# A change to a kernel

A Trainium2 kernel in raw Bass. Each change is traced through the code before it is run; then its result is given, and at the end why.

## The inputs

From the reference program:

~~~python
D_MODEL = 2048
BATCH = 1
SEQ = 512
DEPTH = 1
CTX_LEN = 256
GRID_W = 64
D_MIX = D_MODEL
D_GDN = D_MIX // 2
D_RWKV = D_MIX - D_GDN
GDN_HEAD = 128
GDN_HEADS = D_GDN // GDN_HEAD
RWKV_HEAD = 64
RWKV_HEADS = D_RWKV // RWKV_HEAD
CONV_K = 5
CHUNK = 64
LORA_W = 96
LORA_A = 96
EPS = 1e-6
GN_EPS = 64e-5
GDN_COLS = 4 * D_GDN + 4 * GDN_HEADS
RWKV_SHIFT_COLS = 3 * D_RWKV + 2 * LORA_W + 2 * LORA_A
RWKV_COLS = RWKV_SHIFT_COLS + D_RWKV
IN_COLS = GDN_COLS + RWKV_COLS
_first_inputs = first_inputs
_narrow_inputs = first_inputs
D_MIX_2 = D_MODEL
HEAD_DIM = 64
D_ATTN = D_MIX_2 // 2
D_CONV = D_MIX_2 - D_ATTN
N_Q_HEADS = D_ATTN // HEAD_DIM
N_KV_HEADS = 4
GQA_GROUP = N_Q_HEADS // N_KV_HEADS
D_KV = N_KV_HEADS * HEAD_DIM
WINDOW = 128
BLOCK = 128
CONV_WIDTH = 31
CONV_GROUPS = D_CONV // HEAD_DIM
N_BUCKETS = 32
MAX_DISTANCE = 128
LN_EPS = 1e-5
ALPHA = (2.0 * DEPTH) ** 0.25
BETA = (8.0 * DEPTH) ** -0.25
D_IN = sum(SPLIT_SIZES)
_first_inputs_2 = second_inputs
def setup_inputs(seed=0):
    out = dict(first_inputs(seed))
    for name, value in second_inputs(seed + 1).items():
        if name != "x":
            out[name + "_2"] = value
    return out
def setup_inputs(seed=0):
    import zlib
    import numpy as np
    out = dict(_drawn_inputs(seed))
    spreads = {}
    factors = {'sinks_2': 2.88, 'conv_b_2': 8.0}
    for name, (base, spread) in spreads.items():
        noise = np.random.default_rng([zlib.crc32(name.encode()), seed]).standard_normal(out[name].shape)
        drawn = base * np.exp(spread * noise) if base else spread * noise
        out[name] = jnp.asarray(drawn.astype(out[name].dtype))
    for name, factor in factors.items():
        out[name] = (out[name] * factor).astype(out[name].dtype)
    return out
~~~

## The kernel

This version passes the check below. Parts that the changes do not touch are left out, as marked.

~~~python
import math
from contextlib import ExitStack
import concourse.bass as bass
from concourse import mybir
F32 = mybir.dt.float32
F32R = mybir.dt.float32r
ALU = mybir.AluOpType
ACT = mybir.ActivationFunctionType
AX_X = mybir.AxisListType.X
P = 128
D = 2048
KT = D // P
LAT, CTX = 512, 256
TOK = LAT + CTX
GH = 8
PAIRS = 8
# ... lines 17 to 20 left out
UN = 6
# ... lines 22 to 37 left out
def program(nc, io, out):
    ctx = ExitStack()
    with ctx:
        def sb(name, shape, dtype=F32, scope=ctx):
            return scope.enter_context(nc.sbuf_tensor(name, shape, dtype))
        def pb(name, shape):
            return ctx.enter_context(nc.psum_tensor(name, shape, F32))
        def sem(name):
            return ctx.enter_context(nc.semaphore(name))
# ... lines 47 to 49 left out
        gate = sb("gate", [P, KT])
        gc = sb("gc", [P, GH, 6, UN])
        RP = sb("RP", [P, PAIRS, R_NPAR])
        mod2 = sb("mod2", [P, 48])
        csk = sb("csk", [P, 3 * KT])
# ... lines 55 to 57 left out
        first, work = ctx.enter_context(ExitStack()), ctx.enter_context(ExitStack())
        hT = mixers.enter_context(nc.sbuf_tensor("hT", [P, KT, TOK], F32, side="right"))
        ring = sb("ring", [P, RING, HK, P], scope=first)
        arena = sb("arena", [P, io["arena"]], scope=first)
# ... lines 62 to 66 left out
        C = io["cst_at"]
        ident = cst[:, C["ident"]:C["ident"] + P]
        ones = cst[:, C["ones"]:C["ones"] + P]
# ... lines 70 to 77 left out
        def pr(name, n=1, k=0):
            return par[:, Q[name] + k:Q[name] + k + n]
        gate_rows = nc.dram_tensor("gate_rows", [3, 2, GH, GT], F32, kind="Internal").ap()
# ... lines 81 to 83 left out
        ydram = nc.dram_tensor("ydram", [16, P, LAT], F32, kind="Internal").ap()
# ... lines 85 to 87 left out
        at = [0]
        def carve(*shape):
            n = 1
            for s in shape:
                n *= s
            v = env["arena"][:, at[0]:at[0] + n]
            at[0] += n
            assert at[0] <= env["arena"].shape[1], at[0]
            if len(shape) == 1:
                return v
            names = "abcd"[:len(shape)]
            return v.rearrange("p (" + " ".join(names) + ") -> p " + " ".join(names),
                               **{k: s for k, s in zip(names[1:], shape[1:])})
        S = {}
# ... lines 102 to 104 left out
        ga_d = nc.dram_tensor("ga_d", [GH, P, 3 * TOK + LAT], F32, kind="Internal").ap()
        gv_d = nc.dram_tensor("gv_d", [GH, P, TOK], F32, kind="Internal").ap()
        gs_d = nc.dram_tensor("gs_d", [GH, P, GS_N], F32, kind="Internal").ap()
        nr_d = nc.dram_tensor("nr_d", [GH, 10, P], F32, kind="Internal").ap()
        rk_d = nc.dram_tensor("rk_d", [PAIRS, 2, 3, P, 2, UN, 64], F32, kind="Internal").ap()
        rx_d = nc.dram_tensor("rx_d", [PAIRS, 2, P, 2, UN, 64], F32, kind="Internal").ap()
        rv_d = nc.dram_tensor("rv_d", [PAIRS, 2, P, 2, UN, 64], F32, kind="Internal").ap()
        re_d = nc.dram_tensor("re_d", [PAIRS, 2, P, 2, UN], F32, kind="Internal").ap()
        rb_d = nc.dram_tensor("rb_d", [PAIRS, P, LAT], F32, kind="Internal").ap()
        rz_d = nc.dram_tensor("rz_d", [PAIRS, P, LAT], F32, kind="Internal").ap()
# ... lines 115 to 122 left out
                env["arena"] = sb("arena_b", [P, GATES], scope=gates_work)
# ... lines 124 to 129 left out
                env["arena"] = sb("arena_p", [P, WORK], scope=halves_of_h)
            if prefixes == "rg":
                halves_of_h.close()
                env["arena"] = sb("arena_r", [P, CORE], scope=work)
# ... lines 134 to 140 left out
                env["arena"] = sb("arena2", [P, io["arena"] - KT * LAT - 4 * HK * P])
# ... lines 142 to 147 left out
def phase_mod(nc, e):
    io, hT, par, cst, gate, mod2, carve, pr = (e[k] for k in ("io", "hT", "par", "cst", "gate", "mod2", "carve", "pr"))
    S, pj, xu, tp8, ones, ident, rows = (e[k] for k in ("S", "pj", "xu", "tp8", "ones", "ident", "rows"))
# ... lines 151 to 272 left out
            dve.tensor_tensor(mod[:], modc[:, 0:32, 0:2], pr("b_ada", 64).rearrange("p (n s) -> p n s", s=2), ALU.add).then_inc(S["a_d"], 1)
# ... lines 274 to 285 left out
def phase_gates(nc, e):
    io, hT, carve, S, pj, rows = (e[k] for k in ("io", "hT", "carve", "S", "pj", "rows"))
# ... lines 288 to 307 left out
    with nc.Block() as block:
# ... lines 309 to 356 left out
        def _(dve):
# ... lines 358 to 383 left out
            for d in range(2):
                first = 15 if d else 0
# ... lines 386 to 428 left out
def delta_core(nc, e, free):
    io, S, xu, tp, pjl, pjc, ident, ones, lmask, incl, pr = (
# ... lines 431 to 437 left out
        at, view = [0], free[name]
        def carve(*shape):
            n = 1
            for s in shape:
                n *= s
            at[0] += n
            assert at[0] <= view.shape[1], (name, at[0], view.shape[1])
            return shaped(view[:, at[0] - n:at[0]], *shape) if len(shape) > 1 else view[:, at[0] - n:at[0]]
        return carve
    soon, carve, last = carver("soon"), carver("then"), carver("last")
    A = soon(3 * TOK + LAT)
    k_a, KB, q_a = A[:, 0:TOK], shaped(A[:, TOK:3 * TOK], 2, TOK), A[:, 3 * TOK:3 * TOK + LAT]
    G = shaped(free["G"], 2, TOK)
    ET = shaped(free["ET"], 2, UN, P)
# ... lines 452 to 455 left out
    T = carve(2, UN, P)
# ... lines 457 to 459 left out
    KL = [carve(2, UN, P) for _ in range(2)]
# ... lines 461 to 471 left out
    gate, mod2, acc = e["gate"], e["mod2"], e["arena"][:, CORE - 16 * 512:].rearrange("p (g c) -> p g c", c=512)
    shares = pjc[:, 0:64]
    NT, NX = 8, 6
    def size(l):
        return 8 << l
    def delta_sync(sp):
        def load_a(a):
            if a:
                sp.wait_ge(S["g_mt"], a)
                sp.wait_ge(S["g_d"], a)
            sp.dma_start(A, ga_d[a]).then_inc(S["g_la"], 16)
            for d in range(2):
                sp.dma_start(G[:, d, 0:LAT], gate_rows[0, d, a, 0:LAT].partition_broadcast(P)).then_inc(S["g_lg"], 16)
                sp.dma_start(G[:, d, LAT:TOK], gate_rows[0, d, a, GC:GT].partition_broadcast(P)).then_inc(S["g_lg"], 16)
# ... lines 486 to 531 left out
    def delta_tensor(pe):
# ... lines 533 to 579 left out
        def norm(m, n):
            if n == 1:
                pe.wait_ge(S["g_sq"], m + 1)
                pe.matmul(ss, ones, sq, start=True, stop=True).then_inc(S["g_ss"], 1)
# ... lines 584 to 590 left out
        def scan(m):
# ... lines 592 to 594 left out
            for j in range(UN):
# ... lines 596 to 603 left out
                for d in range(2):
                    u = G_ORDER[d][j]
                    if j == 0:
                        pe.wait_ge(S["g_tt"], m * NT + NT - 1 + d)
# ... lines 608 to 616 left out
                if j >= 2:
                    if j > 2:
                        pe.wait_ge(S["g_o"], m * 8 + 2 * (j - 2))
                    elif m:
# ... lines 621 to 627 left out
        def rest(heads_out):
            for n in range(18):
                start(1, n)
# ... lines 631 to 644 stand in the diff
        def start(a, n):
            if n == 0:
                act.wait_ge(S["g_d"], a + 1)
                act.activation(ET[:], ET[:], ACT.Relu, scale=-1.0).then_inc(S["g_e"], 1)
                act.wait_ge(S["g_e"], 2 * a + 1)
                act.activation(ET[:], ET[:], ACT.Exp, scale=-1.0)
                act.activation(tail[a % 3][:], tail[a % 3][:], ACT.Exp).then_inc(S["g_e"], 1)
        def invert(b, n):
            if n in G_TURN:
                l = G_TURN.index(n)
                s = size(l)
                for d in range(2):
                    act.wait_ge(S["g_tr"], b * NT + l * 2 + d + 1)
                    o, i = (halves(TT[b % 2][:, d], s, 1 - d), halves(tp[:, d], s, 1 - d)) if l else (T[:, d], tp[:, d])
                    act.activation(o, i, ACT.Copy).then_inc(S["g_tt"], 1)
        def norm(m, n):
# ... lines 661 to 663 left out
            elif n == 2:
# ... lines 665 to 683 left out
        def rest(heads_out):
# ... lines 685 to 690 left out
            act.wait_ge(S["r_st"], 1 + 16 * PAIRS)
# ... lines 692 to 697 left out
    def delta_vector(dve):
# ... lines 699 to 738 left out
        def invert(b, n):
# ... lines 740 to 758 left out
            elif n in (G_VALUES, G_KEYS):
                w = n - G_VALUES
                dve.wait_ge(S["g_vk"], 2 * b + w + 1)
                for d in range(2):
                    dst, c = (KL[b % 2][:, d], tail[b % 3][:, d]) if w else (bV[b % 2][:, d], gc[:, b, 2 + d])
# ... lines 764 to 817 left out
        def rest(heads_out):
            dve.memset(eps[:], 1e-6).then_inc(S["g_v0"], 1)
            for n in range(18):
                if n in OUT_DVE:
                    heads_out(OUT_DVE.index(n))
                invert(0, n) if n < 3 else None
                start(1, n)
# ... lines 825 to 837 stand in the diff
def stream(sp, e, src, half, tiles, start=0):
    ring, w_loaded, w_used = e["ring"], e["w_loaded"], e["w_used"]
    with sp.Fori(start, tiles // 2) as i:
# ... lines 841 to 845 left out
def split_weights(pool, e, done, loaded, first, halves_n):
    S, ring, w_loaded, w_used = (e[k] for k in ("S", "ring", "w_loaded", "w_used"))
    hi, lo = e["parts"]
    one = e["ones"][:, 0:1].to_broadcast([P, HK * P])
    with pool.Fori(0, halves_n // RING) as i:
        for s in range(RING):
# ... lines 852 to 854 left out
            pool.wait_ge(S[done], DONE + first + i * RING + s - 1)
            pool.tensor_tensor(h, w, one, ALU.mult).then_inc(S[done + "h"], 1)
            pool.wait_ge(S[done + "h"], first + i * RING + s + 1)
            pool.tensor_tensor(l, w, h.bitcast(F32), ALU.subtract).then_inc(w_used, 1)
def column_tile(pe, e, done, lat, ready, each=None):
    S, high, low, w_used = (e[k] for k in ("S", "high", "low", "w_used"))
    w_high, w_low = e["parts"]
    for hf in range(2):
        pe.wait_ge(w_used, ready + hf)
        wh, wl = w_high[:, hf], w_low[:, hf]
        for k in range(HK):
# ... lines 866 to 869 left out
            ah, al = high[:, kk], low[:, kk]
            pe.matmul(lat, wh[:, c], ah, start=kk == 0, stop=False)
            pe.matmul(lat, wh[:, c], al, start=False, stop=False)
# ... lines 873 to 884 stand in the diff
        eng.dma_start(e["lb_d"][:, g].rearrange("u (i j) -> i u j", j=16),
                      LT[s].rearrange("p d u t -> p (d u) t")[:, :, at:at + 16]).then_inc(S[q + "_h1"], 16)
def blocks_in(sp, e, S, q, a, LBr, LB):
    sp.wait_ge(S[q + "_h1"], 128 * a + 128)
    for d, dst in enumerate((LBr[0:48], LB[64:112])):
        sp.dma_start(dst, e["lb_d"][6 * d:6 * d + 6].rearrange("u g c -> (u g) c")).then_inc(S[q + "_h2"], 16)
# ... lines 891 to 905 left out
def begin_blocks(dve, S, q, a, ZB, first):
    if not first:
# ... lines 908 to 934 left out
def half_tile(pe, e, lat, ctxp, s, hf):
    high, low, wh, wl = (e[k] for k in ("high", "low", "wh", "wl"))
    for k in range(HK):
        kk = hf * HK + k
        for n, (w, a) in enumerate(((wh, high), (wh, low), (wl, high))):
            first, final = kk == 0 and n == 0, kk == KT - 1 and n == 2
# ... lines 941 to 945 left out
    S = e["S"]
# ... lines 947 to 951 left out
    S = e["S"]
# ... lines 953 to 968 left out
def phase_proj(nc, e):
    io, carve, S, pj, xu, tp8, blk, istk, rst, RP, pr = (
        e[k] for k in ("io", "carve", "S", "pj", "xu", "tp8", "blk", "istk", "rst", "RP", "pr"))
    C, cst, unused = (e[k] for k in ("C", "cst", "unused"))
    rk_d, rx_d, rv_d, re_d, rb_d, rz_d = (e[k] for k in ("rk_d", "rx_d", "rv_d", "re_d", "rb_d", "rz_d"))
# ... lines 974 to 1002 left out
    gate_rows, nr_d, ga_d, gv_d, gs_d, ones, ident = (
# ... lines 1004 to 1018 left out
    with nc.Block() as block:
# ... lines 1020 to 1140 left out
                    half_tile(pe, e, lats[b][:, 0:LAT], ctxs[b][:, 0:CTX] if ctx else None, 2 * b + hf, hf).then_inc(S["p_done"], 1)
# ... lines 1142 to 1218 left out
        def _(act):
# ... lines 1220 to 1229 left out
            def scaled(h, j):
                src, dst = raws[j], mixed[j]
# ... lines 1232 to 1406 left out
        def _(dve):
# ... lines 1408 to 1437 left out
                dve.tensor_tensor(sg, cs, sg, ALU.subtract).then_inc(S["p_cs"], 1)
# ... lines 1439 to 1453 left out
                dve.tensor_tensor(gi[:, 0:LAT], r, gi[:, 0:LAT], ALU.mult).then_inc(S["p_x"], 1)
# ... lines 1455 to 1529 left out
                dve.scalar_tensor_tensor(kds, r, prm(i, R_RK), kds, ALU.mult, ALU.mult).then_inc(S["p_rk"], 1)
# ... lines 1531 to 1536 left out
                dve.tensor_tensor(kds, v[:, 0:LAT], up[0][:, 0:LAT], ALU.mult).then_inc(S["p_bv"], 1)
# ... lines 1538 to 1547 left out
            dve.memset(eps[:], 1e-6).then_inc(S["p_v0"], 1)
            dve.memset(VX[:], 0.0).then_inc(S["p_v0"], 1)
# ... lines 1550 to 1562 left out
            for j in range(4):
                x = (raw_k, raw_v)[j % 2]
                weights(2 * j + 4)
                dve.wait_ge(S["p_ev"], j + 1)
                link(dve.tensor_scalar(lora[part, j], x[part], lc[part, j, 0:1], None, ALU.mult))
                shift(dve, lora[:, j], x, lc[:, j], 6, part)
                shift(dve, lora[:, j], x, lc[:, j], 4, part).then_inc(S["p_mix"], 1)
# ... lines 1570 to 1575 left out
            mixes(0, 1, "p_kr")
            weights(16)
            mixes(0, 2, "p_mv")
# ... lines 1579 to 1583 left out
            dve.wait_ge(S["p_mix"], 4)
            dve.wait_ge(S["p_split"], 2 * TILES)
OUT_DVE, OUT_ACT, OUT_AT = (0, 2, 4, 9), (0, 2, 4, 11), 7
def phase_rwkv(nc, e):
    io, carve, S, pj, xu, tp8, istk, RP = (
        e[k] for k in ("io", "carve", "S", "pj", "xu", "tp8", "istk", "RP"))
    rk_d, rx_d, rv_d, re_d, rb_d, rz_d, ydram, unused = (
# ... lines 1591 to 1600 stand in the diff
    RX, MB, MC = ([carve(2, NL[hh], 64) for hh in range(2)] for _ in range(3))
    eg = [carve(2, UN) for _ in range(2)]
    Xs = carve(2, UN, 32)
    e["at"][0] = max(e["at"][0], at_set + 19800)
    at_out = e["at"][0]
    Oc, osq = carve(8, 64), carve(8, 64)
# ... lines 1607 to 1615 stand in the diff
    incl64, strict64 = (bmask[:, 12 + q * 128:140 + q * 128].rearrange("p (d t) -> p d t", d=2) for q in range(2))
    rp = carve(R_NPAR)
    mean, rstd = carve(8), carve(8)
    eps = carve(1)
    arena = e["arena"]
    free = dict(Z=Z, LBr=LBr, LB=LB, ZBr=ZBr, ZB=ZB, tm=tm, bmask=bmask[:, 0:8], soon=soon, G=G, LT=delta_LT, ET=ET,
                then=arena[:, at_set:at_out], last=arena[:, at_out:at_kept])
    delta_sync, delta_tensor, delta_scalar, delta_vector = delta_core(nc, e, free)
    csk, acc = e["csk"], e["arena"][:, CORE - 16 * 512:].rearrange("p (g c) -> p g c", c=512)
# ... lines 1625 to 1629 left out
    HEADS = (slice(0, 64), slice(64, 128))
    MERGE = 3
    NT, NX = 2 * MERGE, 2 * MERGE - 2
# ... lines 1633 to 1637 left out
    def slot(hh, j, d):
        return r_slots(d, hh).index(chunk(hh, j, d))
    def lmask64(level, d):
        at = 12 + 2 * 2 * 64 + ((level - 4) * 2 + d) * 32
        return bmask[:, at:at + 32]
    def load_set(eng, a, there):
        i, hh = a // 2, a % 2
        eng.dma_start(RX[hh][:].rearrange("p d u t -> p d (u t)"), rx_d[i, hh, :, :, 0:NL[hh]].rearrange("p d u t -> p d (u t)")).then_inc(there, 16)
        eng.dma_start(KX[hh][:].rearrange("p d u t -> p (d u t)"), rk_d[i, hh, 0].rearrange("p d u t -> p (d u t)")).then_inc(there, 16)
        eng.dma_start(V[hh][:].rearrange("p d u t -> p (d u t)"), rv_d[i, hh].rearrange("p d u t -> p (d u t)")).then_inc(there, 16)
        eng.dma_start(eg[hh][:].rearrange("p d u -> p (d u)"), re_d[i, hh].rearrange("p d u -> p (d u)")).then_inc(there, 16)
    def set_there(eng, a):
        if a:
            eng.wait_ge(S["r_lp"], a * SET)
        else:
            eng.wait_ge(S["r_ls"], SET)
# ... lines 1654 to 1657 left out
    with nc.Block() as block:
        @block.gpsimd
        def _(pool):
            for n, name in enumerate(("r_y", "r_st")):
                pool.memset(unused[:, n:n + 1], 0.0).then_inc(S[name], 1)
            def weights(x):
                pool.dma_start(late[:, x % LATE], io["w_ada"][8 + x // 16, :, x % 16]).then_inc(S[f"r_lw{x % LATE}"], 16)
            for x in range(LATE):
                weights(x)
# ... lines 1667 to 1680 stand in the diff
        @block.sync
# ... lines 1682 to 1690 stand in the diff
                sp.dma_start(z[:], rz_d[i]).then_inc(S["r_lb"], 16)
            def blocks_there(a):
                sp.wait_ge(S["r_pa"], a * 2 + 2)
                blocks_out(sp, e, S, "r", a, LT[a % 2], range(4))
                blocks_in(sp, e, S, "r", a, LBr, LB)
            def blocks_back(a):
                inverse_out(sp, e, S, "r", a, ZBr, ZB)
# ... lines 1698 to 1711 stand in the diff
        @block.tensor
        def _(pe):
            delta_start, delta_rest = delta_tensor(pe)
            def done(last, sem):
                for ins in last:
# ... lines 1717 to 1726 stand in the diff
                if name == "BT":
# ... lines 1728 to 1745 stand in the diff
                                          start=True, stop=True) for hs in HEADS]
# ... lines 1747 to 1754 stand in the diff
                        last = [pe.matmul(o[hs, d, u], T[hs, d, u] if l else TT[a % 2][hs, d, u], istk[hs], start=True, stop=True)
                                for hs in HEADS]
# ... lines 1757 to 1766 stand in the diff
                        last = [pe.matmul(o[hs, d, u], LT[a % 2][hs, d, u], T[hs, d, u], start=True, stop=True) for hs in HEADS]
                    done(last, "r_x")
            def right(a, l):
                o = bank(a, f"right{l}")
                for d in range(2):
                    pe.wait_ge(S["r_xs"], a * NX + (l - 1) * 2 + d + 1)
                    for u in range(UN):
# ... lines 1774 to 1786 stand in the diff
                    right(a, R_RIGHT.index(n) + 1)
            def scan(i, hh, fill):
                m = i * 2 + hh
                O = outs[i % 2]
                for j in range(UN):
                    at = [(d, chunk(hh, j, d), slot(hh, j, d)) for d in range(2)]
                    if j == 0:
                        set_there(pe, m)
                        pe.wait_ge(S["r_tt"], m * NT + NT)
                    for d, c, u in at:
                        for hs in HEADS:
                            pe.matmul(W_[hs, d], LC[hh][hs, d, u], V[hh][hs, d, u], start=d == 0, stop=False, skip_group_check=True)
                    pe.wait_ge(S["r_s"], states_by(m, j))
                    for d, c, u in at:
                        last = [pe.matmul(W_[hs, d], KX[hh][hs, d, u], St[hs, d], start=False, stop=True, skip_group_check=True) for hs in HEADS]
                    done(last, "r_w")
                    for d, c, u in at:
                        for hs in HEADS:
                            pe.matmul(DS_[hs, d], CT[hh][hs, d, u], V[hh][hs, d, u], start=d == 0, stop=False, skip_group_check=True)
                    for d, c, u in at:
                        for hs in HEADS:
                            pe.matmul(DS_[hs, d], istk[hs], St[hs, d], start=False, stop=False, skip_group_check=True)
                    for d, c, u in at:
                        if c < 8:
                            begins = hh == 0 and j == 4 and d == 0
                            if begins and i >= 2:
                                pe.wait_ge(S["r_y"], i)
# ... lines 1814 to 1818 left out
                    pe.wait_ge(S["r_wc"], m * 6 + j + 1)
# ... lines 1820 to 1823 left out
                    pe.wait_ge(S["r_sac"], m * 6 + j + 1)
# ... lines 1825 to 1833 left out
            def heads_out(i):
                pe.wait_ge(S["r_yx"], i + 1)
                for c in range(8):
                    last = [pe.matmul(outs[i % 2][hs, c], Oc[hs, c], istk[hs], start=True, stop=True) for hs in HEADS]
                done(last, "r_yt")
            def pair(i, more, first=False):
                def fill0(n):
                    prepare(i * 2 + 1, n)
                    if n == OUT_AT and not first:
# ... lines 1843 to 1850 left out
            products(0)
# ... lines 1852 to 1855 left out
                pair(i, True)
            pair(PAIRS - 1, False)
            delta_rest(lambda: heads_out(PAIRS - 1))
# ... lines 1859 to 1881 stand in the diff
                    for d in range(2):
# ... lines 1883 to 1888 stand in the diff
                    act.wait_ge(S["r_w"], m * 12 + 2 * j + 2)
                    if j:
                        act.wait_ge(S["r_sa"], m * 12 + 2 * j)
                    act.activation(W[:], W_, ACT.Copy, scale=-1.0).then_inc(S["r_wc"], 1)
                    if j == 0 and m + 1 < 2 * PAIRS:
                        load_set(act, m + 1, S["r_lp"])
                    for n in range(3 * j, 3 * j + 3):
                        fill(n)
            def heads_out(i, n):
                if n == 0:
                    act.wait_ge(S["r_oc"], i + 1)
                    act.activation(osq[:].rearrange("p c t -> p (c t)"), Oc[:].rearrange("p c t -> p (c t)"), ACT.Square).then_inc(S["r_sq"], 1)
                elif n == 1:
                    act.wait_ge(S["r_vr"], i + 1)
                    act.activation(rstd[:], rstd[:], ACT.Sqrt, bias=eps[:], scale=1.0 / 64).then_inc(S["r_sd"], 1)
                elif n == 2:
                    act.wait_ge(S["r_lb"], i * 32 + 32)
                    act.activation(zs[:], z[:], ACT.Sigmoid).then_inc(S["r_zs"], 1)
                else:
                    act.wait_ge(S["r_y"], 1 + i + 1)
                    act.dma_start(ydram[i + 8], ybuf[:]).then_inc(S["r_st"], 16)
            def pair(i, more, first=False):
                def fill0(n):
                    if n in OUT_ACT and not first:
# ... lines 1913 to 1930 left out
        def _(dve):
            delta_start, delta_rest = delta_vector(dve)
            n_ = [0]
            def link(ins):
                n_[0] += 1
                ins.then_inc(S["r_v"], 1)
                dve.wait_ge(S["r_v"], n_[0])
            dve.memset(eps[:], 64e-5).then_inc(S["r_v0"], 1)
            dve.memset(LB, 0.0).then_inc(S["r_v0"], 1)
            dve.wait_ge(S["r_v0"], 2)
            dve.wait_ge(S["r_b16"], 16)
            def group(a, name, n):
                hh, o = a % 2, bank(a, name)
                dve.wait_ge(S["r_q"], a * 6 + 2 * n + 2)
                dst, mask, nu = {"LC": (LC, strict64, UN), "MB": (MB, incl64, NL[hh]), "MC": (MC, incl64, NL[hh])}[name]
                dve.tensor_tensor(dst[hh][:], o[:, :, 0:nu], mask.unsqueeze(2).to_broadcast([P, 2, nu, 64]), ALU.mult).then_inc(S["r_pd"], 1)
            def spread(a):
                dve.wait_ge(S["r_h4"], 64 * a + 64)
                dve.tensor_tensor(TT[a % 2][:].rearrange("p d u (b j) -> p (d u) b j", j=16),
                                  Z[:].rearrange("p d u j -> p (d u) j").unsqueeze(2).to_broadcast([P, 2 * UN, 4, 16]),
                                  bmask[:, 8:12].unsqueeze(1).unsqueeze(3).to_broadcast([P, 2 * UN, 4, 16]), ALU.mult).then_inc(S["r_t"], 2)
            def blocks(a, n):
                if n == R_TURNED:
                    begin_blocks(dve, S, "r", a, ZB, a == 0)
                    blocks_turn(dve, S, "r", a, LBr, LB)
                for k in R_STEPS.get(n, ()):
                    step_blocks(dve, S, "r", a, k, LB, ZB, tm)
# ... lines 1958 to 1968 stand in the diff
                    for d in range(2):
                        dve.wait_ge(S["r_x"], a * 2 * NX + (l - 1) * 4 + 2 * d + 2)
                        mk = lmask64(l + 3, d).rearrange("p (n b) -> p n b", b=b).unsqueeze(1).to_broadcast([P, UN, 32 // b, b])
                        dve.tensor_tensor(Xs[:, d].rearrange("p u (n b) -> p u n b", b=b), halves(o[:, d], b, d), mk, ALU.mult).then_inc(S["r_xs"], 1)
                if n in R_RIGHT:
                    l = R_RIGHT.index(n) + 1
                    b, o = 8 << l, bank(a, f"right{l}")
                    for d in range(2):
                        dve.wait_ge(S["r_u"], a * 2 * NX + (l - 1) * 4 + 2 * d + 2)
                        v = halves(T[:, d], b, d)
                        dve.tensor_tensor(v, v, o[:, d, :, 0:32].rearrange("p u (n b) -> p u n b", b=b), ALU.add).then_inc(S["r_t"], 1)
            def scan(i, hh, fill):
                m = i * 2 + hh
                egs = eg[hh][:].rearrange("p d u -> p (d u)")
                for j in range(UN):
# ... lines 1984 to 1987 left out
                    dve.wait_ge(S["r_sa"], m * 12 + 2 * j + 2)
                    dve.tensor_copy(SA[j % 2][:], SA_).then_inc(S["r_sac"], 1)
                    fill(3 * j + 1)
                    dve.wait_ge(S["r_ds"], m * 12 + 2 * j + 2)
                    dve.tensor_tensor(St[:], DS_, egs[:, u0:u1 + 1:u1 - u0].unsqueeze(2).to_broadcast([P, 2, 64]), ALU.mult).then_inc(S["r_s"], 1)
                    fill(3 * j + 2)
            def heads_out(i, n):
                O, yT = outs[i % 2], outs[i % 2].rearrange("p c t -> p (c t)")
                if n == 0:
                    dve.wait_ge(S["r_o"], outs_by(2 * i + 1))
# ... lines 1998 to 2000 left out
                    dve.tensor_tensor(Oc[:], O, mean.unsqueeze(2).to_broadcast([P, 8, 64]), ALU.subtract).then_inc(S["r_oc"], 1)
                elif n == 1:
                    dve.wait_ge(S["r_sq"], i + 1)
                    dve.tensor_reduce(rstd[:], osq[:], AX_X, ALU.add).then_inc(S["r_vr"], 1)
                elif n == 2:
                    dve.wait_ge(S["r_sd"], i + 1)
                    link(dve.reciprocal(rstd[:], rstd[:]))
                    dve.tensor_tensor(Oc[:], Oc[:], rstd.unsqueeze(2).to_broadcast([P, 8, 64]), ALU.mult).then_inc(S["r_yx"], 1)
                    dve.wait_ge(S["r_zs"], i + 1)
                    link(dve.tensor_tensor(z[:], z[:], zs[:], ALU.mult))
                else:
                    dve.wait_ge(S["r_yt"], 2 * i + 2)
                    link(dve.scalar_tensor_tensor(bv[:], yT, rp[:, R_GG:R_GG + 1], bv[:], ALU.mult, ALU.add))
                    dve.wait_ge(S["r_st"], 1 + i * 16)
                    dve.scalar_tensor_tensor(ybuf[:], bv[:], rp[:, R_GB:R_GB + 1], z[:], ALU.add, ALU.mult).then_inc(S["r_y"], 1)
            def pair(i, more, first=False):
# ... lines 2017 to 2025 stand in the diff
                def fill1(n):
                    if more:
                        prepare(i * 2 + 2, n)
                        blocks(i * 2 + 3, n)
                    else:
                        delta_start(0, n)
                if i:
                    dve.wait_ge(S["r_s"], i * 13)
                dve.memset(St[:], 0.0).then_inc(S["r_s"], 1)
                scan(i, 0, fill0)
                scan(i, 1, fill1)
            for n in range(18):
# ... lines 2038 to 2043 stand in the diff
            pair(PAIRS - 1, False)
            delta_rest(lambda n: heads_out(PAIRS - 1, n))
def phase_out(nc, e):
    io, carve, S, pj, gate, mod2, pr, ones = (e[k] for k in ("io", "carve", "S", "pj", "gate", "mod2", "pr", "ones"))
# ... lines 2048 to 2170 left out
def phase_two(nc, e):
    io, ring, carve, S, pj, xu, tp8, pr, ones, ident, mod2, out = (
# ... lines 2173 to 2217 left out
    with nc.Block() as block:
# ... lines 2219 to 2262 left out
        def _(pe):
# ... lines 2264 to 2269 left out
            for i in range(4):
# ... lines 2271 to 2276 left out
                def scores(h):
                    if h >= 2:
                        pe.wait_ge(S["n_at"], i * 2 + h // 2)
                    hs = slice(64 * (h % 2), 64 * (h % 2) + 64)
# ... lines 2281 to 2293 left out
                def values(h):
# ... lines 2295 to 2297 left out
                    hs = slice(64 * (h % 2), 64 * (h % 2) + 64)
# ... lines 2299 to 2378 left out
        def _(act):
# ... lines 2380 to 2403 left out
            for i in range(4):
# ... lines 2405 to 2425 left out
                T = 8 * i
# ... lines 2427 to 2512 left out
        def _(dve):
# ... lines 2514 to 2539 left out
            def unit(u):
# ... lines 2541 to 2556 left out
            def gate(i, j):
# ... lines 2558 to 2609 left out
            def norm_rows(n, view, base, which):
# ... lines 2611 to 2615 left out
                dve.wait_ge(S["z_rt"], which)
                dve.reciprocal(rstd[:], rstd[:]).then_inc(S["z_rr"], 1)
                dve.wait_ge(S["z_rr"], which)
# ... lines 2619 to 2640 left out
            for t in range(EARLY):
                dve.wait_ge(S["n_done"], DONE + A + 4 * BODY + 16 + EARLY + t + 1)
                dve.scalar_tensor_tensor(X[:, t], early[t], mod2[:, 32 + t:33 + t], X[:, t], ALU.mult, ALU.add).then_inc(S["z_r"], 1)
# ... lines 2644 to 2649 left out
            with dve.Fori(2, KT // 2) as i:
                for t in range(2):
                    dve.wait_ge(S["n_done"], DONE + A + 4 * BODY + 16 + i * RING + 2 * t + 2)
                    x = X[:, bass.ds(i * 2 + t, 1)].rearrange("p a t -> p (a t)")
                    dve.scalar_tensor_tensor(x, banks[t], mod2[:, bass.ds(i * 2 + t + 32, 1)], x, ALU.mult, ALU.add).then_inc(S["z_r"], 1)
# ... lines 2655 to 2659 left out
PHASES = [(phase_mod, "a"), (phase_gates, "b"), (phase_proj, "pq"), (phase_rwkv, "rg"),
          (phase_out, "o"), (phase_two, "nz")]
SEMS = """a_par a_cst a_rows a_zero a_add a_x a_sig a_sq a_ss a_eps a_rt a_scl a_xn a_h a_hc a_cs a_mc a_d a_used a_row a_turn a_w0 a_w1 a_w2 a_w3 a_w4 a_w5 a_w6 a_w7
# ... lines 2663 to 2669 stand in the diff
def constants():
    import numpy as np
    cols, at, n = [], {}, 0
# ... lines 2673 to 2675 left out
        at[name] = n
# ... lines 2677 to 2680 left out
    add("ones", np.ones((P, P)))
# ... lines 2682 to 2822 left out
WORK, CORE = 14608, 49440
DV_R = 19
~~~

## The check

Each version is built for the chip and then run in the instruction-level simulator with its race detector on. The run must end, and the outputs must be finite and agree with the reference within bounds. A version can fail by a data race, a semaphore race, a deadlock, NaN or inf, wrong values, a read of memory that it has not written, or a refusal by the build. The simulator fills memory that was never written with NaN and refuses most reads of bytes that still belong to an earlier tile.

## Change 1, to the kernel above

~~~diff
--- before.py
+++ after.py
@@ -631,14 +631,13 @@
                 invert(0, n)
                 if n == OUT_AT:
                     heads_out()
-                if 1 < n:
-                    if n == 2:
-                        pe.wait_ge(S["r_lu"], 256)
-                    for q in range(4 * n - 8, 4 * n - 4):
-                        last = pe.matmul(shares[:, q:q + 1], acc[:, q // 4, q % 4 * P:q % 4 * P + P], ones[:, 0:1], start=True, stop=True)
-            last.then_inc(S["g_sh"], 1)
             for m in range(GH):
                 scan(m)
+            for q in range(64):
+                if q % 4 == 0:
+                    pe.wait_ge(S["r_lu"], 4 * q + 16)
+                last = pe.matmul(shares[:, q:q + 1], acc[:, q // 4, q % 4 * P:q % 4 * P + P], ones[:, 0:1], start=True, stop=True)
+            last.then_inc(S["g_sh"], 1)
             norm(GH - 1, 1)
         return start, rest
     def delta_scalar(act):
@@ -825,13 +824,13 @@
                 invert(0, n) if n >= 3 else None
             dve.wait_ge(S["r_st"], 1 + 16 * PAIRS)
             start(2, 0)
-            dve.wait_ge(S["g_sh"], 1)
-            dve.tensor_tensor(gate[:], shares[:, 0:KT], pr("b_ada", 96).rearrange("p (n s) -> p n s", s=2)[:, 32:48, 0], ALU.add)
-            dve.tensor_tensor(mod2[:], shares[:, KT:64], pr("b_ada2", 48), ALU.add).then_inc(S["g_md"], 1)
             for m in range(GH):
                 scan(m)
             for n in range(4, 6):
                 norm(GH - 1, n)
+            dve.wait_ge(S["g_sh"], 1)
+            dve.tensor_tensor(gate[:], shares[:, 0:KT], pr("b_ada", 96).rearrange("p (n s) -> p n s", s=2)[:, 32:48, 0], ALU.add)
+            dve.tensor_tensor(mod2[:], shares[:, KT:64], pr("b_ada2", 48), ALU.add).then_inc(S["g_md"], 1)
             dve.wait_ge(S["g_md"], 1)
         return start, rest
     return delta_sync, delta_tensor, delta_scalar, delta_vector
@@ -873,12 +872,12 @@
             last = pe.matmul(lat, wl[:, c], ah, start=False, stop=kk == KT - 1)
         last.then_inc(S[done], 1)
 STEPS = 15
-LATE = 4
-R_STEPS = {12: range(0, 3), 13: range(3, 6), 14: range(6, 9), 15: range(9, 12), 16: range(12, 15)}
-R_BT, R_CT, R_LC, R_MB, R_MC, R_SPREAD, R_NEXT, R_TURNED, R_DONE = 0, 2, 1, 3, 4, 4, 8, 12, 17
-R_TURN, R_LEFT, R_RIGHT = (5, 9, 12), (6, 10), (7, 11)
+LATE = 3
+R_STEPS = {5: range(0, 2), 6: range(2, 4), 7: range(4, 6), 8: range(6, 8), 9: range(8, 10), 11: range(10, 13), 12: range(13, 15)}
+R_SPREAD, R_BT, R_NEXT, R_LC, R_CT, R_MB, R_MC, R_TURNED, R_DONE = 0, 0, 1, 2, 4, 6, 9, 5, 12
+R_TURN, R_LEFT, R_RIGHT = (1, 7, 11), (3, 8), (5, 10)
 R_ORDER_OF = {name: n for n, name in enumerate(
-    ("BT", "LC", "CT", "MB", "MC", "turn0", "left1", "right1", "next", "turn1", "left2", "right2", "turn2"))}
+    ("BT", "turn0", "next", "LC", "left1", "CT", "right1", "MB", "turn1", "left2", "MC", "right2", "turn2"))}
 def blocks_out(eng, e, S, q, a, LT, of):
     for g in of:
         s, at = slice(16 * g, 16 * g + 16), 16 * g % LT.shape[3]
@@ -1591,10 +1590,10 @@
         e[k] for k in ("rk_d", "rx_d", "rv_d", "re_d", "rb_d", "rz_d", "ydram", "unused"))
     NL = [r_lat(0), r_lat(1)]
     unit = 2 * UN * P
-    soon, G, delta_LT = carve(3 * unit), carve(unit), carve(unit)
-    at_key = e["at"][0]
-    KA, BX, CX, T = (carve(2, UN, 64) for _ in range(4))
-    ET = e["arena"][:, at_key:at_key + unit]
+    KA, BX, CX = ([carve(2, UN, 64) for _ in range(2)] for _ in range(3))
+    soon = e["arena"][:, 0:3 * unit]
+    G, delta_LT, ET = carve(unit), carve(unit), carve(unit)
+    T = carve(2, UN, 64)
     LT = [carve(2, UN, 64) for _ in range(2)]
     at_set = e["at"][0]
     KX, V, BT, CT, LC, TT = ([carve(2, UN, 64) for _ in range(2)] for _ in range(6))
@@ -1607,9 +1606,9 @@
     z, zs, bv, ybuf = carve(LAT), carve(LAT), carve(LAT), carve(LAT)
     W, St = carve(2, 64), carve(2, 64)
     SA = [carve(2, 64) for _ in range(2)]
-    late = carve(LATE, 512)
     e["at"][0] = max(e["at"][0], at_out + 6200)
     at_kept = e["at"][0]
+    late = carve(LATE, 512)
     Z = carve(2, UN, 16)
     LBr, LB, ZBr, ZB, tm = (carve(256) for _ in range(5))
     bmask = carve(12 + 2 * 2 * 64 + 2 * 2 * 32)
@@ -1667,14 +1666,14 @@
             for x in range(256):
                 m, k = x // 16, x % 16
                 which = 0 if m < 4 else 2
-                c, a = csk[:, 3 * k + which:3 * k + which + 1], acc[:, m]
+                c, a, w = csk[:, 3 * k + which:3 * k + which + 1], acc[:, m], late[:, x % LATE]
                 pool.wait_ge(S[f"r_lw{x % LATE}"], x // LATE * 16 + 16)
                 if k == 0:
-                    pool.tensor_scalar(a, late[:, x % LATE], c, None, ALU.mult).then_inc(S["r_lu"], 1)
+                    pool.tensor_scalar(a, w, c, None, ALU.mult).then_inc(S["r_lu"], 1)
                 else:
-                    pool.tensor_scalar(late[:, x % LATE], late[:, x % LATE], c, None, ALU.mult).then_inc(S["r_l2"], 1)
+                    pool.tensor_scalar(w, w, c, None, ALU.mult).then_inc(S["r_l2"], 1)
                     pool.wait_ge(S["r_l2"], x - m)
-                    pool.tensor_tensor(a, late[:, x % LATE], a, ALU.add).then_inc(S["r_lu"], 1)
+                    pool.tensor_tensor(a, w, a, ALU.add).then_inc(S["r_lu"], 1)
                 pool.wait_ge(S["r_lu"], x + 1)
                 if x + LATE < 256:
                     weights(x + LATE)
@@ -1682,9 +1681,9 @@
         def _(sp):
             def load_a(a, of=(0, 1, 2)):
                 for q in of:
-                    dst = (KA, BX, CX)[q]
+                    dst = (KA, BX, CX)[q][a % 2]
                     sp.dma_start(dst[:].rearrange("p d u t -> p (d u t)"),
-                                 rk_d[a // 2, a % 2, q].rearrange("p d u t -> p (d u t)")).then_inc(S["r_la"], 16)
+                                 rk_d[a // 2, a % 2, q].rearrange("p d u t -> p (d u t)")).then_inc(S[("r_la", "r_lc")[a % 2]], 16)
             def load_rest(i):
                 sp.wait_ge(S["r_y"], 1 + i)
                 sp.dma_start(bv[:], rb_d[i]).then_inc(S["r_lb"], 16)
@@ -1698,14 +1697,16 @@
                 inverse_in(sp, e, S, "r", a, Z)
             load_a(0, (0, 1))
             sp.dma_start(bmask, io["base16"]).then_inc(S["r_b16"], 16)
+            load_a(1)
             blocks_there(0)
             blocks_back(0)
             for a in range(1, 2 * PAIRS):
                 if a % 2 == 0:
                     load_rest(a // 2 - 1)
-                sp.wait_ge(S["r_q"], a * 6)
-                load_a(a)
                 blocks_there(a)
+                if a + 1 < 2 * PAIRS:
+                    sp.wait_ge(S["r_q"], a * 6)
+                    load_a(a + 1)
                 blocks_back(a)
             load_rest(PAIRS - 1)
             delta_sync(sp)
@@ -1717,10 +1718,12 @@
                     ins.then_inc(S[sem], 1)
             def products(a):
                 o = bank(a - 1, "next")
-                pe.wait_ge(S["r_la"], a * 48 + 48)
+                if a:
+                    pe.wait_ge(S["r_pe"], a * 2 - 1)
+                pe.wait_ge(S[("r_la", "r_lc")[a % 2]], a // 2 * 48 + 48)
                 for d in range(2):
                     for u in range(UN):
-                        last = [pe.matmul(o[hs, d, u], BX[hs, d, u], KA[hs, d, u], start=True, stop=True) for hs in HEADS]
+                        last = [pe.matmul(o[hs, d, u], BX[a % 2][hs, d, u], KA[a % 2][hs, d, u], start=True, stop=True) for hs in HEADS]
                     done(last, "r_p")
             def group(a, name):
                 hh, o = a % 2, bank(a, name)
@@ -1728,18 +1731,15 @@
                     if a:
                         pe.wait_ge(S["r_t"], a * NT)
                 elif name == "LC":
-                    if a:
-                        pe.wait_ge(S["r_tt"], a * NT)
-                    else:
-                        pe.wait_ge(S["r_pa"], 2)
+                    pe.wait_ge(S["r_tt"], a * NT + 2)
                 elif name == "CT":
-                    pe.wait_ge(S["r_pe"], a * 2 + 1)
+                    pe.wait_ge(S["r_pd"], a * 3 + 1)
                 elif name == "MB":
-                    pe.wait_ge(S["r_pd"], a * 3 + 1)
+                    pe.wait_ge(S["r_pe"], a * 2 + 2)
                     set_there(pe, a)
                 else:
-                    pe.wait_ge(S["r_pe"], a * 2 + 2)
-                left, right = {"BT": (BX, None), "CT": (CX, None), "LC": (CX, KA), "MB": (BX, RX[hh]), "MC": (CX, RX[hh])}[name]
+                    pe.wait_ge(S["r_tt"], a * NT + 4)
+                left, right = {"BT": (BX[hh], None), "CT": (CX[hh], None), "LC": (CX[hh], KA[hh]), "MB": (BX[hh], RX[hh]), "MC": (CX[hh], RX[hh])}[name]
                 for d in range(2):
                     for u in range(NL[hh] if name in ("MB", "MC") else UN):
                         last = [pe.matmul(o[hs, d, u], left[hs, d, u], istk[hs] if right is None else right[hs, d, u],
@@ -1747,8 +1747,12 @@
                 done(last, "r_p" if right is None else "r_q")
             def turn_back(a, l):
                 o = bank(a, f"turn{l}")
-                if l == 0:
-                    pe.wait_ge(S["r_pd"], a * 3 + 2)
+                if l == 0 and a:
+                    pe.wait_ge(S["r_tt"], a * NT)
+                elif l == 0:
+                    pe.wait_ge(S["r_pa"], 2)
+                elif l == 2:
+                    pe.wait_ge(S["r_pd"], a * 3 + 3)
                 for d in range(2):
                     pe.wait_ge(S["r_t"], a * NT + l * 2 + d + 1)
                     for u in range(UN):
@@ -1757,10 +1761,12 @@
                     done(last, "r_tr")
             def left(a, l):
                 o = bank(a, f"left{l}")
-                if l == 1:
-                    pe.wait_ge(S["r_pd"], a * 3 + 3)
+                if l == 2:
+                    pe.wait_ge(S["r_pd"], a * 3 + 2)
                 elif a + 1 < 2 * PAIRS:
                     pe.wait_ge(S["r_pa"], (a + 1) * 2 + 2)
+                else:
+                    pe.wait_ge(S["r_pe"], a * 2 + 1)
                 for d in range(2):
                     pe.wait_ge(S["r_tt"], a * NT + (l - 1) * 2 + d + 1)
                     for u in range(UN):
@@ -1774,13 +1780,15 @@
                         last = [pe.matmul(o[hs, d, u, 0:32], TT[a % 2][hs, d, u], Xs[hs, d, u], start=True, stop=True) for hs in HEADS]
                     done(last, "r_u")
             def prepare(a, n):
-                for at, name in ((R_BT, "BT"), (R_LC, "LC"), (R_CT, "CT"), (R_MB, "MB"), (R_MC, "MC")):
+                if n == R_BT:
+                    group(a, "BT")
+                if n in R_TURN:
+                    turn_back(a, R_TURN.index(n))
+                if n == R_NEXT and a + 1 < 2 * PAIRS:
+                    products(a + 1)
+                for at, name in ((R_LC, "LC"), (R_CT, "CT"), (R_MB, "MB"), (R_MC, "MC")):
                     if n == at:
                         group(a, name)
-                if n == R_NEXT and a + 1 < 2 * PAIRS:
-                    products(a + 1)
-                if n in R_TURN:
-                    turn_back(a, R_TURN.index(n))
                 if n in R_LEFT:
                     left(a, R_LEFT.index(n) + 1)
                 if n in R_RIGHT:
@@ -1859,23 +1867,21 @@
         @block.scalar
         def _(act):
             delta_start, delta_rest = delta_scalar(act)
-            act.dma_start(CX[:].rearrange("p d u t -> p (d u t)"), rk_d[0, 0, 2].rearrange("p d u t -> p (d u t)")).then_inc(S["r_la"], 16)
+            act.dma_start(CX[0][:].rearrange("p d u t -> p (d u t)"), rk_d[0, 0, 2].rearrange("p d u t -> p (d u t)")).then_inc(S["r_la"], 16)
             load_set(act, 0, S["r_ls"])
             act.wait_ge(S["r_v0"], 2)
             def products(a):
                 o = bank(a - 1, "next")
                 for d in range(2):
-                    act.wait_ge(S["r_p"], a * 8 + 2 * d + 2)
+                    act.wait_ge(S["r_p"], a * 8 + 2 * d if a else 2 * d + 2)
                     act.activation(LT[a % 2][:, d], o[:, d], ACT.Copy).then_inc(S["r_pa"], 1)
                 act.wait_ge(S["r_pa"], a * 2 + 2)
                 blocks_out(act, e, S, "r", a, LT[a % 2], range(4, 8))
             def prepare(a, n):
                 if n in (R_BT, R_CT):
                     dst, name = (BT, "BT") if n == R_BT else (CT, "CT")
-                    act.wait_ge(S["r_p"], a * 8 + (6 if n == R_BT else 8))
+                    act.wait_ge(S["r_p"], a * 8 + (6 if n == R_BT else 12 if a + 1 < 2 * PAIRS else 8))
                     act.activation(dst[a % 2][:], bank(a, name), ACT.Copy).then_inc(S["r_pe"], 1)
-                if n == R_NEXT and a + 1 < 2 * PAIRS:
-                    products(a + 1)
                 if n in R_TURN:
                     l = R_TURN.index(n)
                     o, b = bank(a, f"turn{l}"), 8 << l
@@ -1883,6 +1889,8 @@
                         act.wait_ge(S["r_tr"], a * 2 * NT + l * 4 + 2 * d + 2)
                         t, s = (halves(TT[a % 2][:, d], b, 1 - d), halves(o[:, d], b, 1 - d)) if l else (T[:, d], o[:, d])
                         act.activation(t, s, ACT.Copy).then_inc(S["r_tt"], 1)
+                if n == R_NEXT and a + 1 < 2 * PAIRS:
+                    products(a + 1)
             def scan(i, hh, fill):
                 m = i * 2 + hh
                 for j in range(UN):
@@ -1958,11 +1966,11 @@
                 if n == R_DONE:
                     inverse_turn(dve, S, "r", a, ZBr, ZB)
             def prepare(a, n):
+                if n == R_SPREAD:
+                    spread(a)
                 for q, (at, name) in enumerate(((R_LC, "LC"), (R_MB, "MB"), (R_MC, "MC"))):
                     if n == at:
                         group(a, name, q)
-                if n == R_SPREAD:
-                    spread(a)
                 if n in R_LEFT:
                     l = R_LEFT.index(n) + 1
                     b, o = 8 << l, bank(a, f"left{l}")
@@ -2017,9 +2025,6 @@
                 def fill0(n):
                     if n in OUT_DVE and not first:
                         heads_out(i - 1, OUT_DVE.index(n))
-                    if first and n < 3:
-                        for q in range(R_TURNED + 2 * n, R_TURNED + 2 * n + 2):
-                            blocks(1, q)
                     prepare(i * 2 + 1, n)
                     if more:
                         blocks(i * 2 + 2, n)
@@ -2038,6 +2043,7 @@
                 blocks(0, n)
             for n in range(18):
                 prepare(0, n)
+                blocks(1, n)
             pair(0, True, True)
             for i in range(1, PAIRS - 1):
                 pair(i, True)
@@ -2663,7 +2669,7 @@
 b_h b_l b_z b_w b_out b_scan b_x b_p b_tr b_ea b_y b_v b_gc b_ex b_eg
 g_b16 g_d g_ds g_e g_la g_lc g_lg g_lt g_ltc g_lv g_m g_mt g_mtc g_o g_oo g_rt g_s g_sa g_sac g_sh g_md g_sq g_ss g_st g_t g_tr g_tt g_u g_v g_v0 g_vk g_vkc g_w g_wc g_x g_xs g_y g_z g_h1 g_h2 g_h3 g_h4 g_fl g_fb g_zm
 q_conv q_nc q_nl q_ns q_pre q_ps q_rc q_rows q_rw q_sig q_silu q_sq q_ss q_st q_v0 q_vs q_zs q_zz q_tr
-p_bs p_bv p_bz p_cs p_done p_ev p_ex p_hi p_ka p_kr p_lo p_lw p_mix p_mv p_out p_pre p_rk p_rt p_sg p_split p_sq p_ss p_th p_v p_v0 p_vc p_vs p_vt p_vx p_w0 p_w1 p_x p_zs r_b16 r_ds r_la r_lb r_ls r_lp r_m r_o r_oc r_p r_pa r_pe r_q r_s r_sa r_sac r_sd r_sq r_st r_t r_tr r_tt r_u r_v r_v0 r_vr r_w r_wc r_x r_xs r_y r_yt r_yx r_z r_zero r_zs r_lu r_l2 r_lw0 r_lw1 r_lw2 r_lw3 r_h1 r_h2 r_h3 r_h4 r_fl r_fb r_zm r_pd
+p_bs p_bv p_bz p_cs p_done p_ev p_ex p_hi p_ka p_kr p_lo p_lw p_mix p_mv p_out p_pre p_rk p_rt p_sg p_split p_sq p_ss p_th p_v p_v0 p_vc p_vs p_vt p_vx p_w0 p_w1 p_x p_zs r_b16 r_ds r_la r_lc r_lb r_ls r_lp r_m r_o r_oc r_p r_pa r_pe r_q r_s r_sa r_sac r_sd r_sq r_st r_t r_tr r_tt r_u r_v r_v0 r_vr r_w r_wc r_x r_xs r_y r_yt r_yx r_z r_zero r_zs r_lu r_l2 r_lw0 r_lw1 r_lw2 r_lw3 r_h1 r_h2 r_h3 r_h4 r_fl r_fb r_zm r_pd
 o_y0 o_y1 o_y2 o_y3 o_y4 o_y5 o_y6 o_y7 o_w o_x o_xx o_r o_ss o_sq o_v o_rt o_n o_h o_b o_bd o_bm o_done o_doneh o_yh o_yl o_hh o_hl
 n_done n_doneh n_hi n_vt n_ysh n_ysl n_xa n_xs n_pw n_kv n_dup n_ev n_at n_sc n_p n_tr n_pt n_pv n_y n_ks n_cv n_m n_x n_u n_v0 n_v
 z_g z_gm z_xs z_s z_sq z_ss z_u z_y z_r z_c z_rt z_n z_i z_m z_rr z_o z_st""".split()
~~~

### Trace

1. Hunks in order.
- Delta `rest` on PE: the 64 `shares` matmuls (PSUM `pjc`) move behind the scans, with `r_lu` waits per group.
- Delta `rest` on DVE: the `g_sh` wait and the `gate`/`mod2` sums move behind scans and norm.
- Constants: `LATE` 4 to 3, a new slot table (`R_TURNED` 12 to 5, `R_DONE` 17 to 12, `R_SPREAD` to 0), new `R_ORDER_OF`.
- Arena: `KA, BX, CX` doubled and overlaid with `soon`; `ET` gets its own room; `late` moves behind `at_kept`.
- Pool loop: local name `w` only.
- Sync: loads go to slot `a % 2` on `r_la` or `r_lc`, one item ahead.
- PE: new waits per group, turn and left; `prepare` reordered.
- ACT: new `r_p` thresholds, `products` after the turn.
- DVE: `spread` first; `blocks(1, n)` moves into the prologue.
- `SEMS`: `r_lc` added.

2. `shares`: does each group wait long enough? Pool raises `r_lu` once per x, so `acc[:, m]` is complete at 16(m+1). q=0 waits 16, q=4 waits 32, q=60 waits 256. The counts are right. Any other users of `pjc` at the end of the scans would be in left-out lines.

3. Pool with three slots: x=3 waits `r_lw0` at 3//3*16+16 = 32, the second load of slot 0. `weights(x + LATE)` follows `r_lu >= x+1`, so the slot has been read. `r_l2 >= x - m`: at x=17, m=1 that is 16, and the k>0 items up to 17 number 15+1 = 16. Closed.

4. Arena, in floats, with a start of 0 as the overlay implies. `KA, BX, CX` = 3*2*768 = 4608 = 3*1536, so `soon` matches. G, LT and ET add 4608, T 768, LT pair 1536: `at_set` 11520. `at_out` = 31320, `at_kept` = 37520. `late` 1536 gives 39056; Z 192, five 256s, bmask 396, mean/rstd/eps 17 give 40941, plus `R_NPAR`. `acc` begins at 49440 - 8192 = 41248. That leaves 307 floats for `R_NPAR`, whose value is left out; the assert against 49440 holds in any case unless it is huge.

5. Does delta's `load_a(0)`, which has no wait of its own, overwrite live `KA`/`BX`? A is 2816 floats, covering `KA[0]`, `KA[1]`, `BX[0]` and part of `BX[1]`. The last reader is MB(15) at n=6. Sync gets there only after `load_rest(7)` with `r_y >= 8`, which DVE raises in pair 7 at n=9, after its own n=6 wait `r_q >= 94` for MB(15). Ordered.

6. `r_p` counts on PE: products(0) gives 4; then per item BT +2, next +4, CT +2. Products(a) start at 8a-2, so its halves are done at 8a and 8a+2, as `a * 8 + 2 * d` says. BT is at 8a+6, CT at 8a+12, and for a=15 at 8a+8. All match the ACT waits. `r_q` order LC, MB, MC is unchanged.

7. PSUM rotation. `bank` is left out; the waits suggest two alternating places over 13 items. Each item then needs the one two before it evacuated. BT: right2(a-1) by `r_t >= 6a`. turn0: turn2(a-1) by `r_tt >= 6a`. next: BT by `r_pe >= 2a+1`. LC: turn0 by `r_tt >= 6a+2`. left1: next by `r_pa`, or BT for a=15. CT: LC. right1: left1 through `r_xs`, per d. MB: CT. turn1: right1 by `r_t`. left2: MB. MC: turn1. right2: left2. turn2: MC by `r_pd >= 3a+3`. Consistent under that reading.

8. Double-buffered loads: `load_a(2)` follows `r_q >= 6`, meaning MC(0) is complete; the Trainium skill page on TensorE has matmuls complete in program order, so all earlier readers of slot 0 are complete too. PE waits `r_la >= 96` for a=2 and `r_lc >= 48` for a=1. Closed.

9. Does the sync queue still feed the inversion of blocks in time? Its order for an even a is `load_rest(a // 2 - 1)`, then `blocks_there(a)`. `load_rest(i)` begins with `sp.wait_ge(S["r_y"], 1 + i)`.
- a=1: `blocks_there(1)` needs `r_pa >= 4`, from products(1) at n=1 of prepare(0). `r_q >= 6` needs MC(0) at n=9, and DVE's `blocks(1, 5)` before it is served by `blocks_there(1)`. No cycle.
- a=2: `load_rest(0)` needs `r_y >= 1`, given by Pool's memset. Passes.
- a=3: no `load_rest`. Passes.
- a=4: `load_rest(1)` needs `r_y >= 2`.

10. Who raises `r_y` to 2? Only DVE's `heads_out(0, 3)`, ending in `.then_inc(S["r_y"], 1)`. It is called in `pair(1)` by `if n in OUT_DVE and not first: heads_out(i - 1, OUT_DVE.index(n))`, with `OUT_DVE` = (0, 2, 4, 9): in fill0 at n=9.

The same fill0 runs `blocks(i * 2 + 2, n)` = `blocks(4, n)` at each n. With `R_TURNED` = 5, at n=5 DVE runs `begin_blocks` and `blocks_turn(dve, S, "r", 4, LBr, LB)`. `blocks_turn` works on `LBr` and `LB`, which `blocks_in(…, 4, …)` loads with `r_h2`. That load is issued by sync inside `blocks_there(4)`, behind `load_rest(1)` in sync's program.

So DVE at n=5 waits for data sync has not issued, and sync waits for an `r_y` that DVE gives only at n=9. In the old table `R_TURNED` = 12 came after 9, so the cycle was absent.

11. Can anything break it? ACT issues only groups 4 to 7 of `blocks_out`; groups 0 to 3 and all of `blocks_in` are sync's. `r_h1 >= 128*4+128` also stays short. The body of `blocks_turn` is left out, but it must wait for the `r_h2` loads; without a wait it would already be a race on the earlier items. DVE is one in-order stream, so n=9 cannot run before n=5. PE and ACT then stall on later DVE counts.

12. The removed `if first and n < 3` calls are replaced by `blocks(1, n)` over 18 slots in the prologue; each of blocks 1's slots still runs once. No further fault there.

13. Weighing: counts, banks, loads and overlays hold as far as printed. The cycle of step 10 does not depend on timing; it is met in pair 1, well before the moved `shares` code. The forecast is a hang.

Verdict before the run: it deadlocks (chance of passing: 5 in 100).

### Result

The version deadlocked.

~~~text
DeadlockException: Deadlock detected!
simulate(): machine quiescent with 22 timeline(s) still parked — deadlock:
  Core 0: DVE waits for SP, SP waits for DVE.
  The program has branches, so an instruction said to be still to come may never run.
  Core 0: DVE is stuck at I-22313 (TensorCopy, kernel.py:892): r_h2 (Sem195) is 128 and must be >= 160. SP I-9237 (DMACopy, kernel.py:889) would add 16, but comes 6 instructions after I-9229, where SP is stuck; 23 more instructions would add to it.
  Core 0: SP is stuck at I-9229 (DMACopy, kernel.py:1689): r_y (Sem182) is 1 and must be >= 2. DVE I-22361 (TensorScalarPtr, kernel.py:2023) would add 1, but comes 25 instructions after I-22313, where DVE is stuck; 7 more instructions would add to it.
  Core 0: ACT is stuck at I-20836 (EventSemaphore, just before kernel.py:1900): r_w (Sem178) is 30 and must be >= 32. PE I-11524 (Matmult, kernel.py:1809) would add 1, but comes 35 instructions after I-11486, where PE is stuck; 161 more instructions would add to it.
  Core 0: PL is stuck
~~~

## Trying a fix

Step 10 found this: DVE lacks `r_h2` 160 (32*4+32) for item 4, and SP lacks `r_y` 2 in `load_rest(1)`. The cut message's ACT stall follows. `load_rest` must come after `blocks_there(a)` yet before `blocks_back(a)`, since `r_y` comes at n=9, between `R_TURNED` 5 and `R_DONE` 12.

~~~diff
--- before.py
+++ after.py
@@ -1702,10 +1702,10 @@
             blocks_back(0)
             for a in range(1, 2 * PAIRS):
-                if a % 2 == 0:
-                    load_rest(a // 2 - 1)
                 blocks_there(a)
                 if a + 1 < 2 * PAIRS:
                     sp.wait_ge(S["r_q"], a * 6)
                     load_a(a + 1)
+                if a % 2 == 0:
+                    load_rest(a // 2 - 1)
                 blocks_back(a)
             load_rest(PAIRS - 1)
~~~

SP now issues item 4's block loads before waiting for `r_y`, so DVE passes n=5 and reaches n=9. `blocks_back(4)` is needed only after n=12, and `heads_out(1, 2)` reads the `load_rest(1)` data in pair 2. No count or space total changes. The run never reached the delta tail: the moved `shares` in `pjc`, and any load in the left-out lines into the part of `soon` over `CX`, remain the main risks. A pass is likely. Chance of passing: 77 in 100.

The patched version passed the check.

The pass confirms that item 4's block loads no longer sit behind the `r_y` wait, and the forecast's risks in the delta tail did not show. The patched version was not run on a chip. It cures the cycle, keeps the new slot table and adds no wait. `load_rest` gives up its place ahead of the item's blocks and now also follows the `r_q` wait. The moved `shares` code passed only with the rest. The try's "must" is too strict about `blocks_back(a)`: a place after it closes no cycle in the printed lines either, since `r_y` comes at n=9, before `R_DONE` 12, and `heads_out` reads the loaded data only in the next pair.

## Why change 1 failed

The deciding rule is the code's: each engine runs its own program in order, and each awaited increment stood behind the other engine's blocked instruction. Before the change `load_rest` also stood ahead of `blocks_there`, and that was safe, because `R_TURNED` = 12 came after n=9. A chip would hang too, since the Trainium skill page "Debugging Trainium Hangs" lists unsatisfiable semaphore waits as a cause; not run there.

The trace in hindsight. The forecast of a hang was right. Steps 9 to 11 decided it and hold. Step 11 inferred the wait inside the left-out `blocks_turn`; the message settles it. Step 7 rested on a guess that the left-out `bank` alternates two places, and step 4 left `R_NPAR` open. The failing run stopped in pair 1 and did not test the end. The patched version has the same semaphore thresholds and carve order, so its pass leaves no fault that this check finds there.

To carry over. When slots of a software pipeline are renumbered so that a consumer moves earlier, list each queue's program order and check that the load it needs does not sit behind a wait whose increment depends, directly or through another engine, on a later slot of the same consumer engine.
